# A change to a kernel

A Trainium2 kernel in Tile. Each change is traced through the code before it is run; then its result is given, and at the end why.

## The inputs

From the reference program:

~~~python
D_MODEL = 1024
BATCH = 1
SEQ = 256
DEPTH = 2
HEAD_DIM = 64
N_HEADS = D_MODEL // HEAD_DIM
N_HEADS_A = N_HEADS // 2
N_KV_A = N_HEADS_A // 4
N_HEADS_B = N_HEADS - N_HEADS_A
D_FF = 4 * D_MODEL
GRID_W = 64
AXIAL_THETA = 10000.0
ROPE_THETA = 500000.0
ROPE_DIM = HEAD_DIM // 4
BLOCK_Q = 128
DILATED_PATTERNS = ((128, 1), (512, 4), (2048, 16))
NORM_EPS = 1e-6
NEG_INF = -1e30
QA_W = N_HEADS_A * HEAD_DIM
KVA_W = N_KV_A * HEAD_DIM
QB_W = N_HEADS_B * HEAD_DIM
IN_W = QA_W + 2 * KVA_W + 3 * QB_W
MIX_W = QA_W + QB_W
D_MIX = D_MODEL
A_HEADS = (3 * D_MIX) // (8 * HEAD_DIM)
A_WIDTH = A_HEADS * HEAD_DIM
IDX_HEADS = 4
IDX_DIM = HEAD_DIM
DSA_TOPK_MAX = 256
B_HEADS = D_MIX // (4 * HEAD_DIM)
B_QK_DIM = HEAD_DIM // 2
B_WIDTH = B_HEADS * HEAD_DIM
SUBLN_EPS = 1e-5
C_HEADS = A_HEADS
C_WIDTH = C_HEADS * HEAD_DIM
MOBA_BLOCK = 256
MOBA_TOPK = 3
ROPE_FRACTION = 4
MAX_POS_OFFSET = 1024
Q_BLOCK = 128
MOBA_Q_BLOCK = 32
D_FF_2 = 2816
N_EXPERTS = 8
TOP_K_EXPERTS = 2
def setup_inputs(seed=0):
    out = dict(first_inputs(seed))
    for name, value in second_inputs(seed + 1).items():
        if name != "x":
            out[name + "_2"] = value
    return out
def setup_inputs(seed=0):
    import zlib
    import numpy as np
    out = dict(_drawn_inputs(seed))
    spreads = {}
    factors = {'q_norm': 4.516,
     'k_norm': 4.526,
     'out_norm_a': 2.868,
     'out_norm_b': 3.338,
     'diff_lambda_2': 8.0,
     'diff_subln_2': 8.0,
     'b_ada_2': 2.916,
     'g_attn_2': 8.0,
     'g_ffn_2': 7.713,
     'g_final_2': 5.496}
    for name, (base, spread) in spreads.items():
        noise = np.random.default_rng([zlib.crc32(name.encode()), seed]).standard_normal(out[name].shape)
        drawn = base * np.exp(spread * noise) if base else spread * noise
        out[name] = __import__('jax').numpy.asarray(drawn.astype(out[name].dtype))
    for name, factor in factors.items():
        out[name] = (out[name] * factor).astype(out[name].dtype)
    return out
~~~

## The kernel

This version passes the check below. Parts that the changes do not touch are left out, as marked.

~~~python
import itertools
import math
from contextlib import ExitStack, contextmanager
import numpy as np
import concourse.bass as bass
import concourse.tile as tile
from concourse import mybir
from concourse._compat import with_exitstack
F32 = mybir.dt.float32
F32R = mybir.dt.float32r
BF16 = mybir.dt.bfloat16
I32 = mybir.dt.int32
AF = mybir.ActivationFunctionType
ALU = mybir.AluOpType
AX = mybir.AxisListType
PSUM = bass.MemoryType.PSUM
DRAM = bass.MemoryType.DRAM
S = 256
D = 1024
DEPTH = 2
# ... lines 21 to 33 stand in the diff
    t = np.arange(S)
    parts = {}
# ... lines 36 to 42 stand in the diff
    def tables(pos, half, theta):
        freqs = np.float32(theta) ** (-np.arange(half, dtype=f) / f(half))
        ang = (pos.astype(f)[:, None] * freqs.astype(f)[None, :]).astype(f)
        return np.cos(ang).astype(f), np.sin(ang).astype(f)
    cr, sr = tables(t // 64, 16, 10000.0)
    cc, sc = tables(t % 64, 16, 10000.0)
    cp, sp = tables(t, 8, 500000.0)
    def rows(a):
        return a.reshape(2, 128, -1).transpose(1, 0, 2).reshape(128, -1)
    parts["rope_a_c"] = rows(np.concatenate([cr, cr, cc, cc], 1))
    parts["rope_a_s"] = rows(np.concatenate([-sr, sr, -sc, sc], 1))
    parts["rope_b_c"] = rows(np.concatenate([cp, cp], 1))
    parts["rope_b_s"] = rows(np.concatenate([-sp, sp], 1))
    d = np.abs(t[:, None] - t[None, :])
    m = (d <= 64).astype(f) + ((d % 4 == 0) & (d <= 256)) + ((d % 16 == 0) & (d <= 1024))
# ... lines 58 to 64 left out
    return np.ascontiguousarray(np.concatenate([v.astype(f) for v in parts.values()], 1)), offs
# ... lines 66 to 69 left out
def kernel_body(ctx: ExitStack, tc: tile.TileContext, I, out, stop=99):
    nc = tc.nc
    V, A, T, SY = nc.vector, nc.scalar, nc.tensor, nc.sync
    const = ctx.enter_context(tc.tile_pool(name="const", bufs=1))
# ... lines 74 to 76 left out
    acts = ctx.enter_context(tc.tile_pool(name="acts", bufs=2))
    small = ctx.enter_context(tc.tile_pool(name="small", bufs=4))
# ... lines 79 to 81 left out
    dram = ctx.enter_context(tc.tile_pool(name="dram", bufs=1, space=DRAM))
    def bank_a():
        return psA.tile([128, 512], F32, name="pa")
    def bank_t():
        return psT.tile([128, 512], F32, name="pt")
# ... lines 87 to 90 left out
    def bcast(ap, n):
        return bass.AP(tensor=ap.tensor, offset=ap.offset, ap=[[0, 128], [1, n]])
    x = state.tile([128, 2, D], F32, name="x")
    for tb in range(2):
# ... lines 95 to 98 left out
    def kcol(name):
        o, n = _KOFF[name]
        return kc[:, o - b0:o - b0 + n]
    ident = kcol("ident")
# ... lines 103 to 124 left out
    ones = const.tile([128, 128], F32, name="ones")
    V.memset(ones, 1.0)
    c_act = const.tile([128, 8], F32, name="c_act")
    A.activation(c_act, col("c_2", 0), AF.Silu)
    mod_d = dram.tile([DEPTH, 6 * D], F32, name="mod_d")
    rings = {"raw": [wraw] * 5, "cut": [wcut] * 3}
    names = itertools.count()
    turn_of = {"raw": 0, "cut": 0}
    def ring(kind):
        turn_of[kind] += 1
        return rings[kind][turn_of[kind] % len(rings[kind])]
    @contextmanager
    def longer(**more):
        with ExitStack() as c:
            for kind, n in more.items():
                spare = c.enter_context(tc.tile_pool(name=f"{kind}{next(names)}", bufs=n))
                rings[kind] += [spare] * n
# ... lines 142 to 147 stand in the diff
        return t
    def cut(raw):
        shape = [int(s) for s in raw.shape]
        pool = ring("cut")
# ... lines 152 to 158 stand in the diff
        for k in range(n):
            T.matmul(ps, a[k][0], b[0][:, k], start=start and k == 0, stop=False)
            T.matmul(ps, a[k][1], b[0][:, k], start=False, stop=False)
# ... lines 162 to 176 stand in the diff
        v = small.tile(shape, F32, name="nv")
        w = small.tile(shape, F32, name="nw")
        y = small.tile(shape, F32, name="ny")
        V.tensor_scalar(v, src, 1.0 / n, eps, op0=ALU.mult, op1=ALU.add)
        V.tensor_scalar(w.bitcast(I32), v.bitcast(I32), 1, None, op0=ALU.logical_shift_right)
        V.tensor_scalar(y.bitcast(I32), w.bitcast(I32), -1.0, float(0x5F3759DF), op0=ALU.mult, op1=ALU.add)
        for i in range(3):
            V.scalar_tensor_tensor(w, y, -0.5, v, op0=ALU.mult, op1=ALU.mult)
            V.tensor_tensor(out=w, in0=w, in1=y, op=ALU.mult)
            V.scalar_tensor_tensor(dst if i == 2 else y, w, 1.5, y, op0=ALU.add, op1=ALU.mult)
    def split(hi, lo, src, g=None, b=None):
        if b is not None:
            full = small.tile([128, int(src.shape[-1])], F32, name="full", bufs=2)
            A.activation(hi, src, AF.Identity, scale=g, bias=b)
            V.tensor_scalar(full, src, g, b, op0=ALU.mult, op1=ALU.add)
            V.tensor_tensor(out=lo, in0=full, in1=hi.bitcast(F32), op=ALU.subtract)
        elif g is not None:
            A.activation(hi, src, AF.Copy, scale=g)
            V.scalar_tensor_tensor(lo, src, g, hi.bitcast(F32), op0=ALU.mult, op1=ALU.subtract)
        else:
            A.activation(hi, src, AF.Copy)
            V.tensor_tensor(out=lo, in0=src, in1=hi.bitcast(F32), op=ALU.subtract)
    def feature_major(src, g, b=None):
        h = acts.tile([128, 8, 2, S], F32R, name="hT")
        for kp in range(4):
            ps = bank_t().rearrange("p (j t) -> p j t", j=2)
            for j in range(2):
                for tb in range(2):
                    k = 2 * kp + j
                    T.transpose(ps[:, j, tb * 128:tb * 128 + 128], src[:, tb, k * 128:k * 128 + 128], ident)
            for j in range(2):
                k = 2 * kp + j
                split(h[:, k, 0], h[:, k, 1], ps[:, j], g[:, k:k + 1], None if b is None else b[:, k:k + 1])
        return h
    def project(w, groups, h, evac):
        for c0, chunks in groups:
# ... lines 213 to 215 left out
            for cw in chunks:
                ps = [bank_o() for _ in range(2)]
                for kh in range(2):
                    parts = cut(raws[kh][:, :, o:o + cw])
                    for tb in range(2):
                        s = slice(tb * 128, tb * 128 + 128)
                        mm3(ps[tb][:, :cw], [(h[:, kt, 0, s], h[:, kt, 1, s]) for kt in range(4 * kh, 4 * kh + 4)],
                            parts, start=kh == 0, stop=kh == 1)
# ... lines 224 to 226 left out
    def down_piece(w, k0, nk, kn, ps, h, hk0):
        raw = load(w, k0 * 128, nk, 0, D)
        cuts = [cut(raw[:, :, c * 512:c * 512 + 512]) for c in range(2)]
        for tb in range(2):
# ... lines 231 to 256 left out
    def copy_out(dst, src):
        flip[0] ^= 1
        if flip[0]:
            A.activation(dst, src, AF.Copy)
        else:
            V.tensor_copy(dst, src)
# ... lines 263 to 278 left out
        for tb in range(2):
# ... lines 280 to 286 left out
        ps = bank_a().rearrange("p (t k) -> p t k", t=2)
        for tb in range(2):
# ... lines 289 to 291 left out
    def soft(work, ps, mask, scale, causal, name="P"):
# ... lines 293 to 296 left out
        for tb in range(2):
# ... lines 298 to 308 left out
        for tb in range(2):
# ... lines 310 to 312 left out
        ps = bank_t()
        blocks = [(0, 0), (0, 1), (1, 1)] if causal else [(0, 0), (0, 1), (1, 0), (1, 1)]
        n = 128 * len(blocks)
        for i, (kb, tb) in enumerate(blocks):
# ... lines 317 to 324 left out
    def ada_steps(ada_pool, c_wide, layer):
        w = I["w_ada_2"][layer]
        for sec in range(3):
# ... lines 328 to 333 left out
            for kp in range(4):
                ps = bank_t()
                for k in range(2):
                    kt = 2 * kp + k
                    raw = ring("raw").tile([128, 2048], F32, name="raw")
# ... lines 339 to 352 left out
    def second(c2, k2):
# ... lines 354 to 365 left out
        for tb in range(2):
            V.tensor_scalar(ang[:, tb], invf, pos[:, tb:tb + 1], None, op0=ALU.mult)
        V.tensor_scalar(trn, ang, 1.0 / (2.0 * math.pi), 12582912.0, op0=ALU.mult, op1=ALU.add)
        V.tensor_scalar(trn, trn, 12582912.0, None, op0=ALU.subtract)
# ... lines 370 to 378 left out
        A.activation(ang, ang, AF.Sin, scale=0.5)
        A.activation(trn, trn, AF.Sin, scale=-0.5, bias=half_pi)
        V.tensor_tensor(out=trn, in0=trn, in1=ang, op=ALU.mult)
        V.tensor_tensor(out=ang, in0=ang, in1=ang, op=ALU.mult)
# ... lines 383 to 394 left out
        for l in range(DEPTH):
            for i in range(2):
                V.scalar_tensor_tensor(lj, lv[:, l, 2 * i], 1.0, lv[:, l, 2 * i + 1], op0=ALU.mult, op1=ALU.mult,
                                       accum_out=lam[:, l, i:i + 1])
        A.activation(lam, lam, AF.Exp)
        nlam = km.tile([128, DEPTH], F32, name="nlam")
        lam_init = [0.8 - 0.6 * math.exp(-0.3 * l) for l in range(DEPTH)]
        for l in range(DEPTH):
            V.scalar_tensor_tensor(nlam[:, l:l + 1], lam[:, l, 1:2], -lam_init[l], lam[:, l, 0:1],
                                   op0=ALU.add, op1=ALU.subtract)
        def modulation(l):
            rows = k2.tile([48, 128], F32, name="mrows")
            SY.dma_start(rows, mod_d[l].rearrange("(r p) -> r p", p=128))
            mc = k2.tile([128, 6, 8], F32, name="mcols")
            ps = bank_t()
            T.transpose(ps[:, :48], rows, ident[:48, :48])
            V.tensor_copy(mc, ps[:, :48].rearrange("p (a k) -> p a k", a=6))
# ... lines 412 to 419 stand in the diff
            xs = acts.tile([128, 2, D], F32, name="xs", tag="hT")
# ... lines 421 to 426 stand in the diff
                    s = slice(c * 512, c * 512 + 512)
                    t = pool.tile([128, 512], F32, name="gadd", tag="P")
                    V.tensor_tensor(out=t, in0=po[tb, c], in1=gate[:, s], op=ALU.mult)
                    V.tensor_tensor(out=x[:, tb, s], in0=x[:, tb, s], in1=t, op=ALU.add)
                    note(tb, c)
        def mixer(l, mc):
            hT = feature_major(scaled(rstd()), mc[:, 1], mc[:, 0])
            with tc.tile_pool(name=f"mx{l}", bufs=2) as work:
                yhl = acts.tile([128, 8, 2, S], F32R, name="hT")
                pj = work.tile([128, 2, D_IN_2], F32, name="pj", bufs=1)
                def evac(ps, tb, c0, n):
                    A.activation(pj[:, tb, c0:c0 + n], ps, AF.Copy)
# ... lines 439 to 466 left out
                sel = work.tile([128, 2, S], F32, name="sel", bufs=1)
                for tb in range(2):
                    n = 128 * (tb + 1)
                    for r_ in range(8):
                        m8 = small.tile([128, 8], F32, name="m8")
# ... lines 472 to 539 left out
        def dense(l, j, mc):
            hT = feature_major(scaled(rstd()), mc[:, 4], mc[:, 3])
            with longer(**MORE["ff"]), tc.tile_pool(name=f"ff{l}", bufs=2) as work:
                po = banks4()
                pend = None
                for c0, n in FF_GROUPS:
                    uT = work.tile([128, 6, 2, S], F32R, name="uT")
                    sg = work.tile([128, 6, S], F32, name="sg")
                    def evac_gate(f, ps, sg=sg):
                        t = halves(work, ps)
                        s = work.tile([128, S], F32, name="s1")
                        V.tensor_tensor(out=s, in0=ps[:, :S], in1=t, op=ALU.add)
                        A.activation(sg[:, f], s, AF.Silu)
                    def evac_up(f, ps, sg=sg, uT=uT):
                        t = halves(work, ps)
                        s = work.tile([128, S], F32, name="s1")
                        V.tensor_tensor(out=s, in0=ps[:, :S], in1=t, op=ALU.add)
                        V.tensor_tensor(out=s, in0=s, in1=sg[:, f], op=ALU.mult)
                        split(uT[:, f, 0], uT[:, f, 1], s)
                    up_group(I["w_ff_gate_2"][j], c0, n, hT, evac_gate)
                    up_group(I["w_ff_up_2"][j], c0, n, hT, evac_up)
                    if pend:
                        down_rows(I["w_ff_down_2"][j], *pend, 22, po)
# ... lines 563 to 646 stand in the diff
                            T.transpose(ps[:, i, tb * 128:tb * 128 + 128], oh[:, tb, i].bitcast(F32), ident)
# ... lines 648 to 685 stand in the diff
                    for kh in range(2):
                        for wi_, w in enumerate((wg, wu)):
                            raw = load(w[e], kh * 512, 4, c0, n)
                            if between[2 * kh + wi_]:
                                between[2 * kh + wi_]()
                            for c in range(2):
                                mm3(ps[wi_, c][:, :m],
                                    [(hg[:, kt, 0, ei], hg[:, kt, 1, ei]) for kt in range(4 * kh, 4 * kh + 4)],
                                    cut(raw[:, :, c * m:c * m + m]), start=kh == 0, stop=kh == 1)
                    a = work.tile([128, 768], F32, name="act")
                    for c in range(2):
                        s = slice(c * m, c * m + m)
                        A.activation(a[:, s], ps[0, c][:, :m], AF.Silu)
                        V.tensor_tensor(out=a[:, s], in0=a[:, s], in1=ps[1, c][:, :m], op=ALU.mult)
                    return a
                def turn(a, n, put):
                    for f0 in range(0, n // 128, 4):
                        m = min(4, n // 128 - f0)
                        ps = bank_t().rearrange("p (f s) -> p f s", f=4)
                        for f in range(m):
                            T.transpose(ps[:, f], a[:, (f0 + f) * 128:(f0 + f) * 128 + 128], ident)
                        put(f0, m, ps[:, :m])
                def turned_parts(a, n):
                    aT = work.tile([128, 2, 6, 128], F32R, name="aT")
                    turn(a, n, lambda f0, m, ps: split(aT[:, 0, f0:f0 + m], aT[:, 1, f0:f0 + m], ps))
                    return aT
                def down(e, c0, n, aT, pd):
                    for k0 in range(0, n // 128, 3):
                        nk = min(3, n // 128 - k0)
                        raw = load(wd[e], c0 + k0 * 128, nk, 0, D)
                        for c in range(2):
# ... lines 717 to 729 stand in the diff
                for e in range(N_EXP):
                    if e % 2 == 0:
                        hg, back = ready.pop()
                        steps = prepare((e + 2, e + 3), ready) if e + 2 < N_EXP else iter(())
                    for gi, (c0, n) in enumerate(FF_GROUPS):
# ... lines 735 to 741 stand in the diff
                        if todo:
                            down(*todo[:3], aT[0], pd)
                            if gi == 0:
                                finish(e - 1, todo[3], pd)
                        if gi == 0:
                            pd = [bank_a() for _ in range(2)]
                        todo = (e, c0, n, back[:, e % 2])
# ... lines 749 to 767 stand in the diff
                            ps = banks4()
                            for kh in range(2):
                                for wi_, w in enumerate((wg, wu)):
                                    raw = load(w[e], kh * 512, 4, c0, n)
                                    for c in range(2):
                                        for k in range(4):
                                            T.matmul(ps[wi_, c][:, :m], hg[:, 4 * kh + k], raw[:, k, c * m:c * m + m],
                                                     start=kh + k == 0, stop=kh * k == 3)
                            a = work.tile([128, 768], F32, name="act")
                            for c in range(2):
                                s = slice(c * m, c * m + m)
                                A.activation(a[:, s], ps[0, c][:, :m], AF.Silu)
                                V.tensor_tensor(out=a[:, s], in0=a[:, s], in1=ps[1, c][:, :m], op=ALU.mult)
                            aT = work.tile([128, 6, 128], F32, name="aT")
                            turn(a, n, lambda f0, m, ps: V.tensor_copy(aT[:, f0:f0 + m], ps))
                            for k0 in range(0, n // 128, 3):
                                nk = min(3, n // 128 - k0)
                                raw = load(wd[e], c0 + k0 * 128, nk, 0, D)
                                for c in range(2):
                                    for k in range(nk):
                                        f = c0 // 128 + k0 + k
                                        T.matmul(pd[c], aT[:, k0 + k], raw[:, k, c * 512:c * 512 + 512],
# ... lines 790 to 821 stand in the diff
        o0, o1 = _span("rope_a_c", "mult")
        kb = k1.tile([128, o1 - o0], F32, name="kb")
        SY.dma_start(kb, I["konst"][:, o0:o1])
        def k1col(name):
            o, n = _KOFF[name]
            return kb[:, o - o0:o - o0 + n].rearrange("p (t k) -> p t k", t=2)
        qkn = k1.tile([128, 2, DEPTH, 64], F32, name="qkn")
        SY.dma_start(qkn[:, 0].rearrange("p l d -> p (l d)"), bcast(I["q_norm"], DEPTH * 64))
        SY.dma_start(qkn[:, 1].rearrange("p l d -> p (l d)"), bcast(I["k_norm"], DEPTH * 64))
        mult = k1col("mult")
        for tb in range(2):
            for c in range(2):
                note(tb, c)
        for l in range(DEPTH):
            rs = rstd()
            hT = feature_major(x, col("norm1", l))
            yhl = acts.tile([128, 8, 2, S], F32R, name="hT")
            po = {}
            with longer(**MORE["at"]), tc.tile_pool(name=f"at{l}", bufs=2) as work:
                pa = work.tile([128, 2, 768], F32, name="pja", bufs=1)
                pb = work.tile([128, 2, 1536], F32, name="pjb", bufs=1)
                def evac(ps, tb, c0, n):
                    dst = pa[:, tb, c0:c0 + n] if c0 < 768 else pb[:, tb, c0 - 768:c0 - 768 + n]
# ... lines 845 to 930 left out
            with longer(**MORE["ml"]), tc.tile_pool(name=f"ml{l}", bufs=2) as work:
                rs = rstd()
                r2 = small.tile([128, 2], F32, name="r2")
                V.tensor_tensor(out=r2, in0=rs, in1=rs, op=ALU.mult)
                hT = feature_major(x, col("norm2", l))
# ... lines 936 to 952 left out
                for tb in range(2):
                    for c in range(2):
                        s = slice(c * 512, c * 512 + 512)
                        V.scalar_tensor_tensor(x[:, tb, s], po[tb, c], r2[:, tb:tb + 1], x[:, tb, s],
                                               op0=ALU.mult, op1=ALU.add)
                        note(tb, c)
            if stop == 2 * l + 1:
                break
        if stop >= 2 * DEPTH:
            fin = c1.enter_context(tc.tile_pool(name="kf", bufs=1)).tile([128, D], F32, name="fin")
            SY.dma_start(fin, bcast(I["final_norm"], D))
            rs = rstd()
            for tb in range(2):
                for c in range(2):
                    s = slice(c * 512, c * 512 + 512)
                    V.scalar_tensor_tensor(x[:, tb, s], x[:, tb, s], rs[:, tb:tb + 1], fin[:, s], op0=ALU.mult,
                                           op1=ALU.mult)
                    note(tb, c)
    if stop > 2 * DEPTH:
# ... lines 972 to 978 stand in the diff
        'w_exp_gate_2', 'w_exp_up_2', 'w_exp_down_2', 'g_final_2']
_OUTS = [((1, S, D), 'float32')]
def kernel(**inputs):
    import numpy as _np
    import concourse.bacc as _bacc
    import concourse.tile as _tile
    from concourse import mybir as _mybir
    from concourse.bass_utils import run_bass_kernel_spmd as _run
    nc = _bacc.Bacc("TRN2", target_bir_lowering=False, num_devices=1)
    arrays, args = {}, {}
    for name in _INS + ["konst"]:
        a = _KONST if name == "konst" else _np.ascontiguousarray(inputs[name])
        arrays[f"in_{name}_dram"] = a
        args[name] = nc.dram_tensor(f"in_{name}_dram", a.shape, _mybir.dt.from_np(a.dtype), kind="ExternalInput").ap()
    shape, dtype = _OUTS[0]
# ... lines 994 to 998 left out
~~~

## The check

Each version is built for the chip and then run in the instruction-level simulator with its race detector on. The run must end, and the outputs must be finite and agree with the reference within bounds. A version can fail by a data race, a semaphore race, a deadlock, NaN or inf, wrong values, a read of memory that it has not written, or a refusal by the build. The simulator fills memory that was never written with NaN and refuses most reads of bytes that still belong to an earlier tile. Tile gives a tile its slot at its first write; tiles of one tag take their slots in the order in which the code first writes them, while other ready work may be reordered; a deadlock over slots is found when the kernel is built.

## Change 1, to the kernel above

~~~diff
--- before.py
+++ after.py
@@ -21,13 +21,12 @@
 EPS = 1e-6
 NEG = -8e30
 GONE = -3e38
-WHERE = 1
 D_IN = 2304
 D_HID = 4096
 D_IN_2 = 2756
 D_FF = 2816
 N_EXP = 8
-MORE = {"at": {"cut": 1}, "ml": {"raw": 1}, "ff": {"cut": 1}, "mo": {}}
+MORE = {"at": {"cut": 1}, "ml": {"raw": 1}, "ff": {"cut": 1}, "mo": {"raw": 1}}
 FF_GROUPS = ((0, 768), (768, 768), (1536, 640), (2176, 640))
 def _shape_constants():
     f = np.float32
@@ -36,7 +35,7 @@
     parts["ident"] = np.eye(128, dtype=f)
     parts["tri"] = (t[:128, None] < t[None, :128]).astype(f)
     parts["iota"] = np.broadcast_to(np.arange(128, dtype=f), (128, 128))
-    parts["rev8"] = np.broadcast_to(8.0 - np.arange(8, dtype=f), (128, 8))
+    parts["four"] = (t[:128, None] % 32 == t[None, :8]).astype(f)
     def inv2(rot):
         return (1.0 / (np.float32(500000.0) ** (np.arange(0, rot, 2, dtype=f) / f(rot)))).astype(f)
     parts["invf"] = np.broadcast_to(np.concatenate([inv2(16), inv2(8)]), (128, 12))
@@ -142,6 +141,9 @@
             yield
             for kind, n in more.items():
                 del rings[kind][-n:]
+    front = {}
+    def behind(engine):
+        return tc.issue_after(front[engine].ins) if front.get(engine) is not None else ExitStack()
     def load(w, r0, nk, c0, n):
         t = ring("raw").tile([128, nk, n], F32, name="raw")
         SY.dma_start(t, w[r0:r0 + 128 * nk, c0:c0 + n].rearrange("(k p) n -> p k n", p=128))
@@ -152,7 +154,8 @@
         hi = pool.tile(shape, F32R, name="whi")
         lo = pool.tile(shape, F32R, name="wlo")
         A.activation(hi, raw, AF.Copy)
-        V.tensor_tensor(out=lo, in0=raw, in1=hi.bitcast(F32), op=ALU.subtract)
+        with behind("dve"):
+            V.tensor_tensor(out=lo, in0=raw, in1=hi.bitcast(F32), op=ALU.subtract)
         return hi, lo
     def mm3(ps, a, b, start, stop):
         n = len(a)
@@ -162,15 +165,31 @@
         for k in range(n):
             T.matmul(ps, a[k][0], b[1][:, k], start=False, stop=stop and k == n - 1)
     sums = [None]
-    def note(tb, c):
-        if tb + c == 0:
+    def note(tb, c, again=False):
+        if tb + c == 0 and not again:
             sums[0] = small.tile([128, 2, 2], F32, name="sums")
         j0 = small.tile([128, 512], BF16, name="junk", bufs=2)
-        A.activation(j0, x[:, tb, c * 512:c * 512 + 512], AF.Square, accum_out=sums[0][:, tb, c:c + 1])
-    def rstd():
+        A.activation(j0, x[:, tb, c * 512:c * 512 + 512], AF.Square,
+                     accum_out=sums[0][:, tb, c:c + 1])
+    def newton(v, n, out):
+        y = small.tile([128, 2], F32, name="ny1", bufs=8)
+        m = small.tile([128, 1], F32, name="nm1", bufs=8)
+        V.tensor_scalar(y[:, 0:1].bitcast(I32), v.bitcast(I32), -0.5,
+                        float(0x5F3759DF) + (math.frexp(n)[1] - 1) * 2.0 ** 23, op0=ALU.mult, op1=ALU.add)
+        V.tensor_scalar(m, v, -0.5 / (n * n), None, op0=ALU.mult)
+        for i in range(3):
+            V.scalar_tensor_tensor(y[:, 1:2], y[:, 0:1], m, y[:, 0:1], op0=ALU.mult, op1=ALU.mult)
+            last = V.scalar_tensor_tensor(out if i == 2 else y[:, 0:1], y[:, 1:2], 1.5, y[:, 0:1], op0=ALU.add,
+                                          op1=ALU.mult)
+        return last
+    def rstd(first=False):
         rs = small.tile([128, 2], F32, name="rs")
-        V.tensor_tensor(out=rs, in0=sums[0][:, :, 0], in1=sums[0][:, :, 1], op=ALU.add)
-        to_rstd(rs, rs, D, EPS)
+        for tb in range(2):
+            v = small.tile([128, 1], F32, name="nv1", bufs=8)
+            V.tensor_scalar(v, sums[0][:, tb, 0:1], sums[0][:, tb, 1:2], D * EPS, op0=ALU.add, op1=ALU.add)
+            last = newton(v, 32.0, rs[:, tb:tb + 1])
+        if first:
+            front["dve"] = last
         return rs
     def to_rstd(dst, src, n, eps):
         shape = [int(d) for d in dst.shape]
@@ -412,8 +431,8 @@
             for i, g in ((1, "g_attn_2"), (4, "g_ffn_2")):
                 V.scalar_tensor_tensor(mc[:, i], mc[:, i], 1.0, col(g, l), op0=ALU.add, op1=ALU.mult)
             return mc
-        def gate_row(pool, l, i, tag):
-            t = pool.tile([128, D], F32, name="gate_row", tag=tag)
+        def gate_row(pool, l, i, tag, **kw):
+            t = pool.tile([128, D], F32, name="gate_row", tag=tag, **kw)
             SY.dma_start(t, bcast(mod_d[l, i * D:i * D + D], D))
             return t
         def scaled(rs):
@@ -421,6 +440,19 @@
             for tb in range(2):
                 V.tensor_scalar(xs[:, tb], x[:, tb], rs[:, tb:tb + 1], None, op0=ALU.mult)
             return xs
+        def router_weights(j, mc):
+            w32 = k2.tile([128, 8, 32], F32, name="w32")
+            V.memset(w32, 0.0)
+            wr = k2.tile([128, 8, N_EXP], F32, name="wr")
+            SY.dma_start(wr, I["w_router_2"][j].rearrange("(k p) e -> p k e", p=128))
+            wb = k2.tile([128, 8, N_EXP], F32, name="wb")
+            for dst, m in ((w32[:, :, :N_EXP], mc[:, 4]), (wb, mc[:, 3])):
+                V.tensor_tensor(out=dst, in0=wr, in1=m[:, :, None].to_broadcast([128, 8, N_EXP]), op=ALU.mult)
+            ps = bank_t()
+            T.matmul(ps[:, :64], ones, wb.rearrange("p k e -> p (k e)"), start=True, stop=True)
+            base = k2.tile([128, N_EXP], F32, name="base")
+            V.tensor_reduce(base, ps[:, :64].rearrange("p (k e) -> p e k", k=8), axis=AX.X, op=ALU.add)
+            return w32, base
         def gated_add(pool, po, gate):
             for tb in range(2):
                 for c in range(2):
@@ -563,84 +595,95 @@
                     pend = (uT, c0 // 128, n // 128)
                 down_rows(I["w_ff_down_2"][j], *pend, 22, po)
                 gated_add(work, po, gate_row(work, l, 5, tag="sg"))
-        def experts(l, j, mc):
+        def experts(l, j, mc, w32, base):
             wg, wu, wd = I["w_exp_gate_2"][j], I["w_exp_up_2"][j], I["w_exp_down_2"][j]
             G, B = mc[:, 4], mc[:, 3]
-            iota, rev8 = kcol("iota"), kcol("rev8")
             with longer(**MORE["mo"]), tc.tile_pool(name=f"mo{l}", bufs=2) as work:
-                xhl = work.tile([128, 2, 2, D], F32R, name="xhl", bufs=1)
-                xs = scaled(rstd())
-                hT = feature_major(xs, G, B)
-                for tb in range(2):
-                    split(xhl[:, 0, tb], xhl[:, 1, tb], xs[:, tb])
-                wr = work.tile([128, 8, N_EXP], F32, name="wr", bufs=1)
-                SY.dma_start(wr, I["w_router_2"][j].rearrange("(k p) e -> p k e", p=128))
-                whi, wlo = cut(wr)
-                ps = bank_t()
-                for kt in range(8):
-                    T.matmul(ps[:N_EXP], whi[:, kt], hT[:, kt].rearrange("p a t -> p (a t)"), start=kt == 0,
-                             stop=False)
-                    T.matmul(ps[:N_EXP, :S], wlo[:, kt], hT[:, kt, 0], start=False, stop=kt == 7)
-                lt = work.tile([N_EXP, 2, S], F32, name="lt", tag="act")
-                V.tensor_copy(lt[:, 0], ps[:N_EXP, S:])
-                V.tensor_tensor(out=lt[:, 1], in0=ps[:N_EXP, :S], in1=lt[:, 0], op=ALU.add)
-                ps = bank_t()
-                for tb in range(2):
-                    T.transpose(ps[:, tb * 8:tb * 8 + 8], lt[:, 1, tb * 128:tb * 128 + 128], ident[:8, :8])
-                lg = work.tile([128, 2, 8], F32, name="lg", bufs=1)
-                V.tensor_copy(lg, ps[:, :16].rearrange("p (t e) -> p t e", t=2))
-                top = work.tile([128, 2, 2], F32, name="top", bufs=1)
-                pick = work.tile([128, 2, 2, 8], F32, name="pick", bufs=1)
-                key = work.tile([128, 2, 8], F32, name="key", bufs=1)
-                kmax = work.tile([128, 2], F32, name="kmax", bufs=1)
-                def wide(t):
-                    return t[:, :, None].to_broadcast([128, 2, 8])
+                count = work.tile([128, 2, 128], F32, name="count", bufs=1)
                 for i in range(2):
-                    V.tensor_reduce(top[:, i], lg, axis=AX.X, op=ALU.max)
-                    V.tensor_tensor(out=key, in0=lg, in1=wide(top[:, i]), op=ALU.is_equal)
-                    V.tensor_tensor(out=key, in0=key, in1=rev8[:, None, :].to_broadcast([128, 2, 8]), op=ALU.mult)
-                    V.tensor_reduce(kmax, key, axis=AX.X, op=ALU.max)
-                    V.tensor_tensor(out=pick[:, i], in0=key, in1=wide(kmax), op=ALU.is_equal)
-                    if i == 0:
-                        V.scalar_tensor_tensor(lg, pick[:, i], GONE, lg, op0=ALU.mult, op1=ALU.add)
-                cw = work.tile([128, 2, 8], F32, name="cw", bufs=1)
-                w12 = work.tile([128, 2, 2], F32, name="w12", bufs=1)
-                V.tensor_tensor(out=w12[:, 1], in0=top[:, 1], in1=top[:, 0], op=ALU.subtract)
-                A.activation(w12[:, 1], w12[:, 1], AF.Exp)
-                V.tensor_scalar(w12[:, 0], w12[:, 1], 1.0, None, op0=ALU.add)
-                V.reciprocal(w12[:, 0], w12[:, 0])
-                V.tensor_tensor(out=w12[:, 1], in0=w12[:, 1], in1=w12[:, 0], op=ALU.mult)
-                for tb in range(2):
-                    V.tensor_scalar(cw[:, tb], pick[:, 0, tb], w12[:, 0, tb:tb + 1], None, op0=ALU.mult)
-                    V.scalar_tensor_tensor(cw[:, tb], pick[:, 1, tb], w12[:, 1, tb:tb + 1], cw[:, tb], op0=ALU.mult,
-                                           op1=ALU.add)
+                    V.tensor_scalar(count[:, i], kcol("iota"), 1000.0 + 128.0 * i, None, op0=ALU.add)
+                two = work.tile([128, 2, 8], F32, name="two", bufs=1)
+                V.memset(two, -GONE)
                 one_b = work.tile([128, 2, 128], BF16, name="one_b", bufs=1)
                 V.tensor_copy(one_b[:, 0], kcol("tri"))
                 V.memset(one_b[:, 1], 1.0)
+                rows = acts.tile([128, 3, D], F32, name="rows", tag="hT")
+                for i, v in enumerate((mod_d[l, 4 * D:5 * D], mod_d[l, 3 * D:4 * D], I["g_ffn_2"][l])):
+                    SY.dma_start(rows[:, i], bcast(v, D))
+                V.scalar_tensor_tensor(rows[:, 0], rows[:, 0], 1.0, rows[:, 2], op0=ALU.add, op1=ALU.mult)
+                gate = gate_row(work, l, 5, "gate", bufs=1)
+                xT = acts.tile([128, 8, S], F32, name="xT", tag="hT")
+                for kp in range(4):
+                    ps = bank_t().rearrange("p (j t) -> p j t", j=2)
+                    for i in range(2):
+                        for tb in range(2):
+                            k = 2 * kp + i
+                            T.transpose(ps[:, i, tb * 128:tb * 128 + 128], x[:, tb, k * 128:k * 128 + 128], ident)
+                    A.activation(xT[:, 2 * kp:2 * kp + 2], ps, AF.Copy)
+                rs = rstd(True)
+                ps = bank_t()
+                for kt in range(8):
+                    c = 32 * (kt % 4)
+                    T.matmul(ps[c:c + 32, :S], w32[:, kt], xT[:, kt], start=kt < 4, stop=kt >= 4, tile_position=(0, c))
+                lt = work.tile([128, S], F32, name="lt", tag="act")
+                A.activation(lt, ps[:, :S], AF.Copy)
+                ps = bank_t()
+                for tb in range(2):
+                    T.matmul(ps[:, tb * 8:tb * 8 + 8], lt[:, tb * 128:tb * 128 + 128], kcol("four"), start=True,
+                             stop=True)
+                lg = work.tile([128, 2, 8], F32, name="lg", bufs=1)
+                for tb in range(2):
+                    V.scalar_tensor_tensor(lg[:, tb], ps[:, tb * 8:tb * 8 + 8], rs[:, tb:tb + 1], base, op0=ALU.mult,
+                                           op1=ALU.add)
+                m8 = work.tile([128, 2, 8], F32, name="m8r", bufs=1)
+                left = work.tile([128, 2, 8], F32, name="left", bufs=1)
+                for tb in range(2):
+                    V.max(m8[:, tb], lg[:, tb])
+                V.tensor_copy(two[:, :, 0:2], m8[:, :, 0:2])
+                for tb in range(2):
+                    V.match_replace(left[:, tb], two[:, tb], lg[:, tb], GONE)
                 sel = work.tile([128, 2, 8], BF16, name="sel", bufs=1)
-                V.tensor_tensor(out=sel, in0=pick[:, 0], in1=pick[:, 1], op=ALU.add)
+                V.tensor_scalar(sel, left, GONE, None, op0=ALU.is_equal)
                 ps = bank_t()
                 T.matmul(ps[:, 0:8], one_b[:, 0], sel[:, 0], start=True, stop=True)
                 T.matmul(ps[:, 8:16], one_b[:, 1], sel[:, 0], start=True, stop=False)
                 T.matmul(ps[:, 8:16], one_b[:, 0], sel[:, 1], start=False, stop=True)
                 T.matmul(ps[:, 16:24], one_b[:, 1], sel[:, 0], start=True, stop=False)
                 T.matmul(ps[:, 16:24], one_b[:, 1], sel[:, 1], start=False, stop=True)
-                slot = work.tile([128, 2, 2, 8], F32, name="slot", bufs=1)
-                V.scalar_tensor_tensor(slot[:, 0], ps[:, 0:16].rearrange("p (t e) -> p t e", t=2), 1000.0, sel,
+                slot = work.tile([128, 2, 8], F32, name="slot", bufs=1)
+                V.scalar_tensor_tensor(slot, ps[:, 0:16].rearrange("p (t e) -> p t e", t=2), 1000.0, sel,
                                        op0=ALU.add, op1=ALU.mult)
-                V.tensor_scalar(slot[:, 1], slot[:, 0], -1128.0, None, op0=ALU.add)
-                V.tensor_scalar(slot[:, 0], slot[:, 0], -1000.0, None, op0=ALU.add)
                 most = work.tile([128, 1], F32, name="most", bufs=1)
                 V.tensor_reduce(most, ps[:, 16:24], axis=AX.X, op=ALU.max)
                 most_i = work.tile([128, 1], I32, name="most_i", bufs=1)
                 V.tensor_copy(most_i, most)
-                acc = work.tile([128, 2, D], F32, name="acc", bufs=1)
+                V.tensor_scalar(m8[:, :, 2], m8[:, :, 0], -1.0, None, op0=ALU.mult)
+                cw = work.tile([128, 2, 8], F32, name="cw", bufs=1)
+                den = work.tile([128, 2], F32, name="den", bufs=1)
+                for tb in range(2):
+                    A.activation(left[:, tb], lg[:, tb], AF.Exp, bias=m8[:, tb, 2:3])
+                    V.scalar_tensor_tensor(cw[:, tb], left[:, tb], 1.0, sel[:, tb], op0=ALU.mult, op1=ALU.mult,
+                                           accum_out=den[:, tb:tb + 1])
+                V.reciprocal(den, den)
+                for tb in range(2):
+                    V.tensor_scalar(cw[:, tb], cw[:, tb], den[:, tb:tb + 1], None, op0=ALU.mult)
+                xhl = work.tile([128, 2, 2, D], F32R, name="xhl", bufs=1)
+                for c in range(2):
+                    for tb in range(2):
+                        s = slice(c * 512, c * 512 + 512)
+                        hi, lo = xhl[:, 0, tb, s], xhl[:, 1, tb, s]
+                        h = rows[:, 2, tb * 512:tb * 512 + 512]
+                        V.scalar_tensor_tensor(h, x[:, tb, s], rs[:, tb:tb + 1], rows[:, 0, s], op0=ALU.mult,
+                                               op1=ALU.mult)
+                        V.tensor_tensor(out=h, in0=h, in1=rows[:, 1, s], op=ALU.add)
+                        A.activation(hi, h, AF.Copy)
+                        V.tensor_tensor(out=lo, in0=h, in1=hi.bitcast(F32), op=ALU.subtract)
                 def route(es, base):
                     n = len(es)
                     oh = work.tile([128, 2, n, 128], F32R, name="oh", bufs=1)
                     for tb in range(2):
                         for i, e in enumerate(es):
-                            V.tensor_scalar(oh[:, tb, i], iota, slot[:, base, tb, e:e + 1], None, op0=ALU.is_equal)
+                            V.tensor_scalar(oh[:, tb, i], count[:, base], slot[:, tb, e:e + 1], None, op0=ALU.is_equal)
                     ps = bank_t().rearrange("p (e t) -> p e t", e=2)
                     for i in range(n):
                         for tb in range(2):
@@ -648,38 +691,34 @@
                     back = work.tile([128, n, S], F32R, name="back")
                     A.activation(back, ps[:, :n], AF.Copy)
                     return oh, back
-                def gather(oh, n, put):
-                    for kp in range(4):
-                        ps = bank_t().rearrange("p (j s) -> p j s", j=2)
-                        for i in range(2):
-                            kt = 2 * kp + i
-                            for q in range(4):
-                                T.matmul(ps[:, i, :n * 128], xhl[:, q % 2, q // 2, kt * 128:kt * 128 + 128],
-                                         oh[:, q // 2].rearrange("p e s -> p (e s)"), start=q == 0, stop=q == 3)
-                        for i in range(2):
-                            put(2 * kp + i, ps[:, i, :n * 128])
-                        yield
+                def gather(oh, ps, kt, parts):
+                    order = [(q, tb) for q in parts for tb in range(2)]
+                    for i, (q, tb) in enumerate(order):
+                        T.matmul(ps, xhl[:, q, tb, kt * 128:kt * 128 + 128], oh[:, tb].rearrange("p e s -> p (e s)"),
+                                 start=i == 0, stop=i == len(order) - 1)
                 def prepare(es, into):
                     oh, back = route(es, 0)
                     yield
                     hg = acts.tile([128, 8, 2, 2, 128], F32R, name="hT")
-                    def put(kt, ps):
-                        split(hg[:, kt, 0].rearrange("p e s -> p (e s)"), hg[:, kt, 1].rearrange("p e s -> p (e s)"),
-                              ps, G[:, kt:kt + 1], B[:, kt:kt + 1])
                     into.append((hg, back))
-                    yield from gather(oh, 2, put)
-                def give_back(e, back, parts, first):
+                    for kt in range(8):
+                        ps = bank_t()
+                        for q in range(2):
+                            gather(oh, ps[:, q * 256:q * 256 + 256], kt, (q,))
+                        copy_out(hg[:, kt].rearrange("p q e s -> p (q e s)"), ps)
+                        if kt % 2:
+                            yield
+                def give_back(e, back, parts, last=False):
                     for tb in range(2):
                         s = slice(tb * 128, tb * 128 + 128)
                         for c in range(2):
                             ps = bank_t()
                             for i, y in enumerate(parts):
                                 T.matmul(ps, back[:, s], y[:, c], start=i == 0, stop=i == len(parts) - 1)
-                            dst = acc[:, tb, c * 512:c * 512 + 512]
-                            if first:
-                                V.tensor_scalar(dst, ps, cw[:, tb, e:e + 1], None, op0=ALU.mult)
-                            else:
-                                V.scalar_tensor_tensor(dst, ps, cw[:, tb, e:e + 1], dst, op0=ALU.mult, op1=ALU.add)
+                            dst = x[:, tb, c * 512:c * 512 + 512]
+                            V.scalar_tensor_tensor(dst, ps, cw[:, tb, e:e + 1], dst, op0=ALU.mult, op1=ALU.add)
+                            if last:
+                                note(tb, c)
                 def gate_up(e, c0, n, hg, ei, between):
                     m = n // 2
                     ps = banks4()
@@ -717,13 +756,16 @@
                             f = c0 // 128 + k0
                             mm3(pd[c], [(aT[:, 0, k], aT[:, 1, k]) for k in range(k0, k0 + nk)],
                                 cut(raw[:, :, c * 512:c * 512 + 512]), start=f == 0, stop=f + nk == 22)
-                def finish(e, back, pd):
+                def finish(e, back, pd, last=False):
                     pool = ring("cut")
                     yh = pool.tile([128, 2, 512], F32R, name="whi")
                     yl = pool.tile([128, 2, 512], F32R, name="wlo")
                     for c in range(2):
-                        split(yh[:, c], yl[:, c], pd[c])
-                    give_back(e, back, (yh, yl), e == 0)
+                        y = work.tile([128, 512], F32, name="y", tag="act")
+                        V.tensor_tensor(out=y, in0=pd[c], in1=gate[:, c * 512:c * 512 + 512], op=ALU.mult)
+                        A.activation(yh[:, c], y, AF.Copy)
+                        V.tensor_tensor(out=yl[:, c], in0=y, in1=yh[:, c].bitcast(F32), op=ALU.subtract)
+                    give_back(e, back, (yh, yl), last)
                 ready, todo, pd, a = [], None, None, None
                 for _ in prepare((0, 1), ready):
                     pass
@@ -735,7 +777,7 @@
                         aT = []
                         between = [None] * 4
                         if todo:
-                            between[WHERE] = lambda a=a, todo=todo, aT=aT: aT.append(turned_parts(a, todo[2]))
+                            between[1] = lambda a=a, todo=todo, aT=aT: aT.append(turned_parts(a, todo[2]))
                         a = gate_up(e, c0, n, hg, e % 2, between)
                         if e % 2 == 1 or gi == 3:
                             next(steps, None)
@@ -749,19 +791,18 @@
                     if e % 2 == 1:
                         for _ in steps:
                             pass
-                gate = work.tile([128, D], F32, name="gate", bufs=1)
-                SY.dma_start(gate, bcast(mod_d[l, 5 * D:6 * D], D))
                 down(*todo[:3], turned_parts(a, n), pd)
-                finish(e, todo[3], pd)
+                finish(e, todo[3], pd, True)
                 crowd = nc.values_load(most_i[0:1, 0:1], min_val=0, max_val=S,
                                        skip_runtime_bounds_check_because="a count of the 256 tokens")
                 with tc.If(crowd > 128):
                     for e in range(N_EXP):
                         oh, back = route((e,), 1)
                         hg = acts.tile([128, 8, 128], F32, name="hT")
-                        for _ in gather(oh, 1, lambda kt, ps: V.tensor_scalar(
-                                hg[:, kt], ps, G[:, kt:kt + 1], B[:, kt:kt + 1], op0=ALU.mult, op1=ALU.add)):
-                            pass
+                        for kt in range(8):
+                            ps = bank_t()[:, :128]
+                            gather(oh, ps, kt, (0, 1))
+                            copy_out(hg[:, kt], ps)
                         pd = [bank_a() for _ in range(2)]
                         for c0, n in FF_GROUPS:
                             m = n // 2
@@ -790,32 +831,37 @@
                                                  start=f == 0, stop=f == 21)
                         y = ring("cut").tile([128, 2, 512], F32, name="whi")
                         for c in range(2):
-                            V.tensor_copy(y[:, c], pd[c])
-                        give_back(e, back[:, 0].bitcast(F32), (y,), False)
-                for tb in range(2):
-                    for c in range(2):
-                        s = slice(c * 512, c * 512 + 512)
-                        V.tensor_tensor(out=acc[:, tb, s], in0=acc[:, tb, s], in1=gate[:, s], op=ALU.mult)
-                        V.tensor_tensor(out=x[:, tb, s], in0=x[:, tb, s], in1=acc[:, tb, s], op=ALU.add)
-                        note(tb, c)
+                            V.tensor_tensor(out=y[:, c], in0=pd[c], in1=gate[:, c * 512:c * 512 + 512], op=ALU.mult)
+                        give_back(e, back[:, 0].bitcast(F32), (y,))
+                    for tb in range(2):
+                        for c in range(2):
+                            note(tb, c, again=True)
         for l in range(DEPTH):
             mc = modulation(l)
+            if l % 2:
+                routing = router_weights(l // 2, mc)
             mixer(l, mc)
             if stop == 5 + 2 * l:
                 kmix.close()
                 return
             if l == DEPTH - 1:
                 kmix.close()
-            (dense if l % 2 == 0 else experts)(l, l // 2, mc)
+            if l % 2 == 0:
+                dense(l, l // 2, mc)
+            else:
+                experts(l, l // 2, mc, *routing)
             if stop == 6 + 2 * l:
                 kmix.close()
                 return
-        last = c2.enter_context(tc.tile_pool(name="last", bufs=1))
-        fin = last.tile([128, D], F32, name="fin2")
+        fin = acts.tile([128, D], F32, name="fin2", tag="hT")
         SY.dma_start(fin, bcast(I["g_final_2"], D))
         rs = rstd()
         for tb in range(2):
-            V.scalar_tensor_tensor(x[:, tb], x[:, tb], rs[:, tb:tb + 1], fin, op0=ALU.mult, op1=ALU.mult)
+            for c in range(2):
+                s = slice(c * 512, c * 512 + 512)
+                V.scalar_tensor_tensor(x[:, tb, s], x[:, tb, s], rs[:, tb:tb + 1], fin[:, s], op0=ALU.mult,
+                                       op1=ALU.mult)
+            SY.dma_start(out[0, tb * 128:tb * 128 + 128], x[:, tb])
     with ExitStack() as c1:
         k1 = c1.enter_context(tc.tile_pool(name="k1", bufs=1))
         ada = ada_all(k1)
@@ -972,7 +1018,8 @@
         with ExitStack() as c2:
             k2 = c2.enter_context(tc.tile_pool(name="k2", bufs=1))
             second(c2, k2)
-    SY.dma_start(out[0].rearrange("(t p) d -> p t d", p=128), x)
+    if stop < 99:
+        SY.dma_start(out[0].rearrange("(t p) d -> p t d", p=128), x)
 _INS = ['x', 'norm1', 'w_in', 'q_norm', 'k_norm', 'out_norm_a', 'out_norm_b', 'w_out', 'norm2', 'w_mlp_in',
         'w_mlp_out', 'final_norm', 'c_2', 'positions_2', 'w_in_2', 'w_out_2', 'diff_lambda_2', 'diff_subln_2',
         'w_ada_2', 'b_ada_2', 'g_attn_2', 'g_ffn_2', 'w_ff_gate_2', 'w_ff_up_2', 'w_ff_down_2', 'w_router_2',
~~~

### Trace

1. The hunks in order.
 - Constants: `WHERE` goes. `"mo"` gains one raw slot. `rev8` becomes `four`, again 8 columns.
 - `front`/`behind`: `cut`'s subtraction gets an ordering edge.
 - `note` gains `again`. `newton` and a new `rstd` use tags `nv1`, `ny1`, `nm1`, with 8 slots each.
 - `gate_row` takes kwargs. `router_weights` adds k2 tiles `w32`, `wr`, `wb`, `base` and one bank_t.
 - `experts`: new routing, and `rows` and `xT` on tag `hT`. `xhl` now holds the modulated input, and `acc` is gone.
 - `route`, `gather`, `prepare`, `give_back`, `finish` are rewritten, with `y` on tag `act`. The crowd branch is rewritten with repeated notes.
 - Tail: `fin2` is on `hT`, with one output DMA per half and the old store under `stop < 99`.

2. `rstd` arithmetic. `v = s0 + s1 + D*EPS`, which is 1024·(mean+eps), so the target is 32/sqrt(v). `math.frexp(32.0)[1]` is 6, so the exponent bump is 5·2^23. The seed constant is 1597463007 + 41943040, below 2^31. The bits times -0.5 go through fp32, an error of some tens of ulps in a seed that three steps refine. `m = -0.5/1024·v`; each step is y·(1.5 + m·y²), whose fixed point is 32/sqrt(v). `rs[:, 0:1]` and `rs[:, 1:2]` are both written at i == 2. Each call takes two slots of eight, and no old one is needed again. The values hold.

3. Does `behind("dve")` make a cycle? `front["dve"]` is set only by `rstd(True)` in layer 1's experts. Cuts of the mixer and dense are traced earlier and get `ExitStack()`. The later cuts follow `last`, which depends on the mixer's notes and on no later cut. The crowd branch calls no `cut`, so no edge enters the If. The edge is between Vector instructions, so it adds only queue order.

4. `router_weights`. `V.memset(w32, 0.0)` precedes the write to `[:, :, :8]`, so all 32 columns are defined. `mc[:, 4]` is already (1+scale)·g, and `mc[:, 3]` is the shift. The ones matmul gives 64 columns summed over partitions on every row. The reduce over k leaves `base` [128, 8]. It has one PSUM input, which is legal for Vector.

5. Router matmuls. kt=0 writes `ps[0:32]` with start, kt=3 writes `ps[96:128]` with start, kt=4 adds to `ps[0:32]`, kt=7 ends at 96. Could four open groups in one bank clear each other? The Trainium skill's PSUM page says a zero region is the bank times the quadrants written, and groups in different quadrants are independent. Each start touches only its own. The row tile is the same for all, and `tile_position=(0, c)` matches the output's start partition. K is 128 and M is 32. All 128 rows of `lt` are written.

6. `four[p, e]` is p%32 == e, so the second matmul adds rows e, 32+e, 64+e and 96+e per token. tb=1's start clears bits of the bank after tb=0's single matmul is complete; data stays. `lg = ps*rs + base` equals the logits of x·rs·G + B. `kcol("four")` sits where `rev8` sat with the same width; `_span` for kc is in left-out lines.

7. Top two. `V.max` sorts all eight. `two` holds the two maxima and six 3e38 values that match nothing. `match_replace` puts GONE over one element per maximum, so a tie still picks two. `sel` is `left == GONE`, both the same fp32 constant. After that `left` is reused for Exp; the read by `sel` comes before it. `m8[:, :, 2]` is overwritten after `two` was copied, and carries -max as a bias. cw = exp(lg-max)·sel over its sum, where the larger term is 1, so there is no division by zero. `accum_out` follows the form used for `lam`.

8. Slots. `slot = (rank+1000)·sel`. A selected token with rank 0 gives 1000 and matches `count[:, 0]` column 0; rank 127 gives 1127. Rank 128 gives 1128 and matches `count[:, 1]` column 0. An unselected token gives 0 and matches nothing. The parameter `base` of `route` hides the tile, but the tile's last use is in `lg`.

9. `xhl`. `rows[:, 0]` becomes (1+scale)·g before `rows[:, 2]` is reused as scratch. Half tb of it is written for c=0, then again for c=1. The reads by Scalar and by the subtraction precede the second write, and tracked accesses order them. The sections 4, 3 and g_ffn match `modulation`. x is read raw here and written only in `give_back`; Tile orders these too.

10. Slots of `hT`: `rows` is 12 KiB and `xT` 8 KiB, both under the 16 KiB slot. Two slots serve both. `hg` for (0,1) needs one free: `xT` ends at the router matmul and `rows` at `xhl`, neither of which depends on `hg`. The next `hg` takes the other slot, as each pair did. In the tail `fin2` follows all of them.

11. `prepare`. kt runs 0 to 7, and q=0 fills columns 0–255, q=1 columns 256–511 of one bank. Group q=0 has ended before q=1's start clears bits. Order `(q, e, s)` matches `hg[:, kt, 0, ei]`. Yields are 1 + 4 as before. Empty slots now hold 0 instead of B; no row of `back` selects them.

12. Does `y` on tag `act` deadlock? At gi=0 of e=1: the old `a` was turned in `between[1]`, the new `a` holds one slot. y0 takes the other. y1 needs a slot while the new `a` waits for the next `gate_up`. Were slots strictly rotated, y1 would wait for that `a`, whose transposes' bank_t tiles are first written after `give_back`'s, a cycle. But slots come from a free pool at first write, and y0 is released by its own copy and subtraction. So y1 takes y0's slot. In the last `finish`, `a` is already turned. This closes on the allocator's free pool, the weakest link here.

13. `finish` multiplies pd by `gate`, then splits; `give_back` adds cw·(back·y) onto x. Gate is per column and cw per token, so the product equals the old form. There is one PSUM input per Vector instruction. The last `note(0,0)` allocates `sums` before the other three. In the If, `again=True` rewrites the same tile, and `accum_out` overwrites, since fresh `sums` are never cleared. If the branch is skipped, the earlier sums stand.

14. Crowd branch: `gather` over (0,1) gives hi+lo in four matmuls, start at i=0, stop at i=3. `y` is F32 and `back` is bitcast, so the types agree.

15. Space. The spare raw slot adds 12 KiB, `acc` frees 8 KiB, and `count`, `w32` and small tiles add about 3 KiB. The kmix pool is closed before. The total stands in left-out lines and cannot be formed.

16. Output. At stop 99, `second` does not return early, and both halves are stored after their scaling. The old store is skipped, so nothing is written twice.

17. Weighing. No fault was found in the printed lines. The remaining risks are the unseen space total and builder acceptance of column-tiled fp32 matmuls. The riskiest new access is `y` on tag `act`, closed by `V.tensor_tensor(out=yl[:, c], in0=y, ...)`, which frees it before the next one. The forecast is a pass.

Verdict before the run: it passes the check (chance of passing: 77 in 100).

### Result

The version passed the check.

## Why change 1 passed

A near version deadlocked:

~~~text
DeadlockException: Deadlock detected!
Tile back_17502 (needed by I-17495, BassTileConditionalBlock from kernel.py::796) is waiting for a slot of tag 'back' (without tag= or offset=, a tile's tag is its name) of pool 'mo1' (bufs=2); only 1 of that tag's slots is held (by back_14783), but this control-flow block can't start until as many are free as its body uses.
If the tiles on a line above must be live at the same time, raise bufs= for their tag or give some of them another tag.
  line 1035, in kernel: with _tile.TileContext(nc) as tc:
~~~

From that version to this one (the hunks that bear on the fault; 6 others are left out):

~~~diff
--- before.py
+++ after.py
@@ -792,9 +792,11 @@
                         for _ in steps:
                             pass
+                down(*todo[:3], turned_parts(a, n), pd)
+                finish(e, todo[3], pd, True)
                 crowd = nc.values_load(most_i[0:1, 0:1], min_val=0, max_val=S,
                                        skip_runtime_bounds_check_because="a count of the 256 tokens")
                 with tc.If(crowd > 128):
-                    for e_ in range(N_EXP):
-                        oh, back_ = route((e_,), 1)
+                    for e in range(N_EXP):
+                        oh, back = route((e,), 1)
                         hg = acts.tile([128, 8, 128], F32, name="hT")
                         for kt in range(8):
@@ -802,36 +804,37 @@
                             gather(oh, ps, kt, (0, 1))
                             copy_out(hg[:, kt], ps)
-                        pd_ = [bank_a() for _ in range(2)]
-                        for c0_, n_ in FF_GROUPS:
-                            m = n_ // 2
+                        pd = [bank_a() for _ in range(2)]
+                        for c0, n in FF_GROUPS:
+                            m = n // 2
                             ps = banks4()
                             for kh in range(2):
                                 for wi_, w in enumerate((wg, wu)):
-                                    raw = load(w[e_], kh * 512, 4, c0_, n_)
+                                    raw = load(w[e], kh * 512, 4, c0, n)
                                     for c in range(2):
                                         for k in range(4):
                                             T.matmul(ps[wi_, c][:, :m], hg[:, 4 * kh + k], raw[:, k, c * m:c * m + m],
                                                      start=kh + k == 0, stop=kh * k == 3)
-                            a_ = work.tile([128, 768], F32, name="act")
+                            a = work.tile([128, 768], F32, name="act")
                             for c in range(2):
                                 s = slice(c * m, c * m + m)
-                                A.activation(a_[:, s], ps[0, c][:, :m], AF.Silu)
-                                V.tensor_tensor(out=a_[:, s], in0=a_[:, s], in1=ps[1, c][:, :m], op=ALU.mult)
+                                A.activation(a[:, s], ps[0, c][:, :m], AF.Silu)
+                                V.tensor_tensor(out=a[:, s], in0=a[:, s], in1=ps[1, c][:, :m], op=ALU.mult)
                             aT = work.tile([128, 6, 128], F32, name="aT")
-                            turn(a_, n_, lambda f0, m, ps: V.tensor_copy(aT[:, f0:f0 + m], ps))
-                            for k0 in range(0, n_ // 128, 3):
-                                nk = min(3, n_ // 128 - k0)
-                                raw = load(wd[e_], c0_ + k0 * 128, nk, 0, D)
+                            turn(a, n, lambda f0, m, ps: V.tensor_copy(aT[:, f0:f0 + m], ps))
+                            for k0 in range(0, n // 128, 3):
+                                nk = min(3, n // 128 - k0)
+                                raw = load(wd[e], c0 + k0 * 128, nk, 0, D)
                                 for c in range(2):
                                     for k in range(nk):
-                                        f = c0_ // 128 + k0 + k
-                                        T.matmul(pd_[c], aT[:, k0 + k], raw[:, k, c * 512:c * 512 + 512],
+                                        f = c0 // 128 + k0 + k
+                                        T.matmul(pd[c], aT[:, k0 + k], raw[:, k, c * 512:c * 512 + 512],
                                                  start=f == 0, stop=f == 21)
                         y = ring("cut").tile([128, 2, 512], F32, name="whi")
                         for c in range(2):
-                            V.tensor_tensor(out=y[:, c], in0=pd_[c], in1=gate[:, c * 512:c * 512 + 512], op=ALU.mult)
-                        give_back(e_, back_[:, 0].bitcast(F32), (y,))
-                down(*todo[:3], turned_parts(a, n), pd)
-                finish(e, todo[3], pd, True)
+                            V.tensor_tensor(out=y[:, c], in0=pd[c], in1=gate[:, c * 512:c * 512 + 512], op=ALU.mult)
+                        give_back(e, back[:, 0].bitcast(F32), (y,))
+                    for tb in range(2):
+                        for c in range(2):
+                            note(tb, c, again=True)
         for l in range(DEPTH):
             mc = modulation(l)
~~~

The riskiest place is the conditional block. `route((e,), 1)` runs for eight experts inside `tc.If(crowd > 128)`, and `back` has two slots (`bufs=2`). The message gives the rule, for a tag whose earlier tiles the body itself does not use: a control-flow block cannot start until as many slots of the tag are free as its body uses, here two.

The near version opened the If while the last `down(*todo[:3], turned_parts(a, n), pd)` and `finish(e, todo[3], pd, True)` still stood behind it. `todo[3]` is `back[:, e % 2]`, so one slot stayed held; `back_14783` is likely the tile of experts 6 and 7. Its last reader, `give_back` inside `finish`, was traced after the block and also updates `x`, which the block updates too. So the block waited for a slot that only code behind it could free.

In this version both calls stand before `crowd = nc.values_load(...)`. They depend on nothing in the block, so `back` is released and both slots become free. The kernel before the change had the same order, which protected it. The near diff changes other things too, but only this move takes the reader of `back` out from behind the block.

On a chip. No chip run of this version is shown, and a pass in the simulator leaves that open.

The trace in hindsight. The forecast was right. The recounts hold: 5·2^23 = 41943040, `rows` 12 KiB, `xT` 8 KiB, one spare `raw` 12 KiB, `acc` 8 KiB, and 1 + 4 yields.

What decided the forecast was the slot work in steps 10 to 12, with step 12 on `y` in tag `act`. The conditional block was never tested for slots: step 14 checked only types and the matmul count there, and step 17 named `y` as the riskiest access. The position of the last `finish` before the If went unremarked.

Step 15 rested on left-out lines, step 6 partly (`_span`), and step 12 on the free-pool reading. The pass settles space, the builder's acceptance of the column-tiled matmuls, and the `act` slots. Whether the crowd branch ran is not shown.

To carry over. When work moves across a `tc.If` in Tile, count for each tag the slots the body uses, and check that the earlier tiles of that tag which the body itself does not use leave that many free or have their last access traced before the block.
